# A change to a kernel

A Trainium2 kernel in raw Bass. Each change is traced through the code before it is run; then its result is given, and at the end why.

## The inputs

From the reference program:

~~~python
D_MODEL = 1024
BATCH = 1
SEQ = 1024
DEPTH = 1
DEC_BATCH = 8
DEC_SEQ = 1
PAST_LEN = 2048
PAGE_SIZE = 128
HEAD_DIM = 64
DIL_GROUPS = ((128, 1), (512, 4), (2048, 16))
N_GROUPS = 3
HEADS_PER_GROUP = 4
N_DIL_HEADS = N_GROUPS * HEADS_PER_GROUP
DIL_WIDTH = N_DIL_HEADS * HEAD_DIM
DIL_OUT = HEADS_PER_GROUP * HEAD_DIM
BLOCK = 128
POOL_WINDOWS = (2, 4, 8, 16)
POOL_GROUP = 128
POOL_WIDTH = POOL_GROUP * len(POOL_WINDOWS)
POOL_STATE = max(POOL_WINDOWS) - 1
MEM_LEN = 256
MEM_HEADS = 4
MEM_HEAD_DIM = 128
MEM_WIDTH = MEM_HEADS * MEM_HEAD_DIM
N_BUCKETS = 32
MAX_DISTANCE = 2048
D_FF = 2816
N_BRANCH = 3
IN_COLS = 3 * DIL_WIDTH + POOL_WIDTH + MEM_WIDTH + N_BRANCH * D_MODEL
EPS = 1e-6
NEG_INF = -1e30
kernel_name = "hybrid_dilated_pool_memory_decoder_step"
_drawn_inputs = setup_inputs
def setup_inputs(seed: int = 0) -> dict:
    key = jax.random.key(seed)
    ks = iter(jax.random.split(key, 40))
    f32 = jnp.float32
    def nrm(shape, scale):
        return jax.random.normal(next(ks), shape, f32) * scale
    def gain(shape):
        return 1.0 + nrm(shape, 0.1)
    D = D_MODEL
    inp = {}
    inp["x_prompt"] = nrm((BATCH, SEQ, D), 1.0)
    inp["x_sample"] = nrm((DEC_BATCH, DEC_SEQ, D), 1.0)
    for g, (win, dil) in enumerate(DIL_GROUPS):
        inp["cache_win%d_kv" % g] = nrm((DEPTH, DEC_BATCH, min(win, PAST_LEN), 2, HEADS_PER_GROUP, HEAD_DIM), 1.0)
    inp["state_pool"] = nrm((DEPTH, DEC_BATCH, POOL_STATE, POOL_WIDTH), 1.0)
    inp["cache_mem_kv"] = nrm((DEPTH, DEC_BATCH, MEM_LEN, 2, MEM_HEADS, MEM_HEAD_DIM), 1.0)
    inp["mem_prompt"] = nrm((BATCH, MEM_LEN, D), 1.0)
    inp["rel_bias"] = nrm((N_BUCKETS, N_DIL_HEADS), 0.5)
    inp["g_ffn1"] = gain((DEPTH, D))
    inp["w1_gate"] = nrm((DEPTH, D, D_FF), D ** -0.5)
    inp["w1_up"] = nrm((DEPTH, D, D_FF), D ** -0.5)
    inp["w1_down"] = nrm((DEPTH, D_FF, D), D_FF ** -0.5)
    inp["g_mix"] = gain((DEPTH, D))
    inp["w_in"] = nrm((DEPTH, D, IN_COLS), D ** -0.5)
    inp["w_pool"] = nrm((DEPTH, len(POOL_WINDOWS), POOL_GROUP, POOL_GROUP), POOL_GROUP ** -0.5)
    inp["pool_scale"] = gain((DEPTH, POOL_WIDTH))
    inp["g_mem"] = gain((DEPTH, D))
    inp["w_mem_kv"] = nrm((DEPTH, D, 2 * MEM_WIDTH), D ** -0.5)
    inp["w_oa"] = nrm((DEPTH, DIL_OUT, D), DIL_OUT ** -0.5)
    inp["w_ob"] = nrm((DEPTH, POOL_WIDTH, D), POOL_WIDTH ** -0.5)
    inp["w_oc"] = nrm((DEPTH, MEM_WIDTH, D), MEM_WIDTH ** -0.5)
    inp["w_out"] = nrm((DEPTH, D, D), D ** -0.5)
    inp["g_ffn2"] = gain((DEPTH, D))
    inp["w2_gate"] = nrm((DEPTH, D, D_FF), D ** -0.5)
    inp["w2_up"] = nrm((DEPTH, D, D_FF), D ** -0.5)
    inp["w2_down"] = nrm((DEPTH, D_FF, D), D_FF ** -0.5)
    inp["g_final"] = gain((D,))
    return inp
def setup_inputs(seed=0):
    import zlib
    import numpy as np
    out = dict(_drawn_inputs(seed))
    spreads = {}
    factors = {}
    for name, (base, spread) in spreads.items():
        noise = np.random.default_rng([zlib.crc32(name.encode()), seed]).standard_normal(out[name].shape)
        drawn = base * np.exp(spread * noise) if base else spread * noise
        out[name] = __import__('jax').numpy.asarray(drawn.astype(out[name].dtype))
    for name, factor in factors.items():
        out[name] = (out[name] * factor).astype(out[name].dtype)
    return out
~~~

## The kernel

This version passes the check below. Parts that the changes do not touch are left out, as marked.

~~~python
from contextlib import ExitStack
import numpy as np
import concourse.bass as bass
from concourse import mybir
F32 = mybir.dt.float32
F32R = mybir.dt.float32r
ALU = mybir.AluOpType
ACT = mybir.ActivationFunctionType
AX_X = mybir.AxisListType.X
P = 128
D = 1024
SEQ = 1024
NS = 8
T = SEQ + NS
KD = D // P
CHUNKS = ((0, 352), (352, 352), (704, 328))
NCH = len(CHUNKS)
CH = CHUNKS[0][1]
TB = SEQ // P
# ... lines 20 to 25 left out
    def __init__(self, eng, sem, base=0):
        self.eng, self.sem, self.base, self.n = eng, sem, base, 0
# ... lines 28 to 32 left out
def clear_semaphores(nc):
    nc.clear_and_free_semaphores(SEMS)
    SEMS.clear()
    nc.all_engine_barrier()
class Stage:
    def __init__(self, nc, name):
        self.nc, self.name, self.ctx = nc, name, ExitStack()
# ... lines 40 to 43 left out
    def sbuf(self, name, shape, dt=F32):
        return self.ctx.enter_context(self.nc.sbuf_tensor(f"{self.name}_{name}", shape, dt))
    def sem(self, name):
        sem = self.nc.alloc_semaphore(f"{self.name}_{name}")
        SEMS.append(sem)
        return sem
    def block(self):
        return self.ctx.enter_context(self.nc.Block())
def chunk(c):
    return slice(CHUNKS[c][0], CHUNKS[c][0] + CHUNKS[c][1])
def width(c):
    return slice(0, CHUNKS[c][1])
class Stream:
    def __init__(self, nc, ctx):
        self.raw = ctx.enter_context(nc.sbuf_tensor("stream_raw", [P, KD, 2 * P], F32))
        self.high, self.low = ([ctx.enter_context(nc.sbuf_tensor(f"stream_{part}{t}", [P, KD, P], F32R))
                                for t in range(2)] for part in ("high", "low"))
        self.arrived = nc.alloc_semaphore("stream_arrived")
        self.rounded = nc.alloc_semaphore("stream_rounded")
        self.split = nc.alloc_semaphore("stream_split")
        self.base = 0
    def load(self, sp, n, w, col, i=None):
# ... lines 66 to 82 left out
    def __init__(self, st, m, which):
        self.m, self.which = m, which
        self.high = st.sem("part_high")
        self.low = st.sem("part_low")
    def gain(self, k):
        return self.m.gain[:, self.which * KD + k:self.which * KD + k + 1]
    def scalar_high(self, act, k, c):
        act.activation(self.m.uh[:, k, chunk(c)], self.m.x[:, k, chunk(c)], ACT.Copy,
                       scale=self.gain(k)).then_inc(self.high, 1)
    def vector_low(self, dve, count, k, c):
        dve.wait_ge(self.high, count)
        dve.scalar_tensor_tensor(self.m.ul[:, k, chunk(c)], self.m.x[:, k, chunk(c)], self.gain(k),
                                 self.m.uh[:, k, chunk(c)].bitcast(F32), ALU.mult, ALU.subtract).then_inc(self.low, 1)
def load_tokens(nc, m, i, gains, first):
    with Stage(nc, "load") as st:
# ... lines 98 to 104 left out
        rows = st.sbuf("table", [NG * HG, NG, 384])
        parts = Parts(st, m, G_FFN1)
# ... lines 107 to 112 left out
        taken = st.sem("taken")
        ones_set = st.sem("ones_set")
        squared = st.sem("squared")
        shifted = st.sem("shifted")
        rooted = st.sem("rooted")
# ... lines 118 to 122 left out
        m.bias_stored = st.sem("stored")
        block = st.block()
# ... lines 125 to 182 left out
        def _(act):
            def square(s):
                b = order_b[s]
                act.wait_ge(tok_in[b], 16)
                if s >= 2:
                    act.wait_ge(squared, s - 1)
                act.activation(junk[0:size(b), s % 2, :], tok[0:size(b), b, :], ACT.Square,
                               accum_out=stat[0:size(b), 0, b:b + 1]).then_inc(squared, 1)
            def root(s):
                b = order_b[s]
# ... lines 193 to 199 stand in the diff
            for b in range(TB):
                square(b + 1)
                root(b)
                if b == 3:
# ... lines 204 to 211 stand in the diff
            act.wait_ge(spread, TB + 1)
# ... lines 213 to 216 left out
        def _(dve):
# ... lines 218 to 231 left out
            def low(c, half):
                for k in range(4 * half, 4 * half + 4):
                    parts.vector_low(dve, KD * c + k + 1, k, c)
# ... lines 235 to 242 left out
            for b in range(TB):
                diagonal(b)
                for half in range(2):
                    n = 2 * b + half
                    dve.wait_ge(turned, n + 1)
                    dve.tensor_copy(m.x[:, 4 * half:4 * half + 4, b * P:(b + 1) * P],
                                    m.ps[:, 1 + n % 4, :].rearrange("p (k t) -> p k t", k=4)).then_inc(taken, 1)
# ... lines 250 to 259 stand in the diff
            dve.wait_ge(ones_set, 2)
            dve.tensor_copy(rows[:, :, 127:127 + REACH + 1],
                            m.ps[0:NG * HG, 7, 0:NG * (REACH + 1)].rearrange("h (g r) -> h g r", g=NG)).then_inc(bias_taken, 1)
# ... lines 263 to 286 stand in the diff
class Norm:
    def __init__(self, st, m, which, banks):
        self.m, self.banks = m, banks
        self.parts = Parts(st, m, which)
        self.sq = st.sbuf("sq", [P, 2, CH])
        self.ssum = st.sbuf("ssum", [P, T])
        self.squared = st.sem("squared")
        self.summed = st.sem("summed")
# ... lines 295 to 309 stand in the diff
        if self.banks[c] in self.banks[:c]:
            pe.wait_ge(self.rooted, self.banks.index(self.banks[c]) + 1)
        pe.matmul(self.m.ps[:, self.banks[c], width(c)], self.m.mean[:, :], self.ssum[:, chunk(c)],
                  start=True, stop=True).then_inc(self.meaned, 1)
    def scalar_root(self, act, c):
        act.wait_ge(self.meaned, c + 1)
        act.activation(self.m.rstd[:, chunk(c)], self.m.ps[:, self.banks[c], width(c)], ACT.Sqrt,
                       bias=self.m.eps[:, :]).then_inc(self.rooted, 1)
    def vector_invert(self, dve, c):
        dve.wait_ge(self.rooted, c + 1)
        dve.reciprocal(self.m.rstd[:, chunk(c)], self.m.rstd[:, chunk(c)]).then_inc(self.inverted, 1)
# ... lines 321 to 323 left out
DOWN_UNITS = NCH * KD
# ... lines 325 to 328 left out
def ffn(nc, m, name, w_gate, w_up, w_down, rest, next_norm, then):
    with Stage(nc, name) as st:
# ... lines 331 to 336 left out
        hid_h = st.sbuf("hid_h", [P, 2, T], F32R)
# ... lines 338 to 344 stand in the diff
        up_split = st.sem("up_split")
# ... lines 346 to 354 left out
        block = st.block()
        stream, base = m.stream, m.stream.base
        wg = w_gate.rearrange("a (k p) f -> p (a k) f", p=P)
# ... lines 358 to 363 stand in the diff
                sp.dma_start(raw_up[:, :, :], wu[:, :, bass.ts(i, 2 * P)]).then_inc(up_in, 16)
# ... lines 365 to 377 left out
        def _(pe):
            def pair(i, last_pair):
                for n in range(GU_UNITS):
# ... lines 381 to 388 stand in the diff
# ... lines 389 to 412 left out
        def _(act):
# ... lines 414 to 436 left out
            if norm:
# ... lines 438 to 447 stand in the diff
# ... lines 448 to 452 left out
# ... lines 453 to 460 stand in the diff
                if more:
                    low_up(i + 1, t)
# ... lines 463 to 469 stand in the diff
# ... lines 470 to 486 left out
                for n in range(DOWN_UNITS):
                    c, o = divmod(n, KD)
                    dve.wait_ge(down_done, i * DOWN_UNITS + (n + 1))
                    dve.scalar_tensor_tensor(m.x[:, o, chunk(c)], m.ps[:, 4 + n % 4, width(c)], 0.5, m.x[:, o, chunk(c)],
                                             ALU.mult, ALU.add).then_inc(down_added, 1)
                    if n == KD - 1 and (more or not norm):
                        low(i, 1, more)
# ... lines 494 to 510 stand in the diff
# ... lines 511 to 516 left out
        squared = st.sem("squared")
        shifted = st.sem("shifted")
        rooted = st.sem("rooted")
# ... lines 520 to 522 left out
        block = st.block()
# ... lines 524 to 529 left out
        def _(pe):
            for b in range(BLOCKS):
                if b >= 4:
                    pe.wait_ge(normed, b - 3)
                for k in range(KD):
                    last = pe.transpose(m.ps[rows(b), 2 * (b % 4) + k // 4, (k % 4) * P:(k % 4 + 1) * P],
                                        m.x[:, k, b * P:min((b + 1) * P, T)], m.ident[:, :])
                last.then_inc(turned, 1)
        @block.scalar
        def _(act):
            def square(b):
                act.wait_ge(turned, b + 1)
                if b >= 2:
                    act.wait_ge(squared, b - 1)
                act.activation(junk[rows(b), b % 2, :], flat(b), ACT.Square,
                               accum_out=stat[rows(b), 0, b:b + 1]).then_inc(squared, 1)
            square(0)
            for b in range(BLOCKS):
                if b + 1 < BLOCKS:
                    square(b + 1)
                act.wait_ge(shifted, b + 1)
                act.activation(stat[rows(b), 1, b:b + 1], stat[rows(b), 1, b:b + 1], ACT.Sqrt).then_inc(rooted, 1)
# ... lines 552 to 568 left out
        def _(sp):
            sp.dma_start(gain[:, :], g_final.partition_broadcast(P)).then_inc(gain_in, 16)
            for b in range(TB):
                sp.wait_ge(normed, b + 1)
                sp.dma_start(yp[:, b, :], tok[:, b, :]).then_inc(out_done, 16)
            sp.wait_ge(normed, BLOCKS)
            sp.dma_start(y_sample.rearrange("n a d -> (n a) d"), tok[0:NS, TB, :]).then_inc(out_done, 16)
            sp.wait_ge(out_done, 16 * BLOCKS)
GROUPS = ((128, 1), (512, 4), (2048, 16))
NG = len(GROUPS)
HG = 4
DH = 64
# ... lines 581 to 584 left out
MH = 4
MEM = 256
# ... lines 587 to 592 left out
RES = GW + 2 * HG
class Product:
    def __init__(self, st, m, w, cols, pairs, then, banks=2 * NCH):
        self.banks = banks
        self.m, self.w, self.cols, self.pairs, self.then = m, w, cols, pairs, then
        self.base = m.stream.base
        self.done = st.sem("product_done")
# ... lines 600 to 611 stand in the diff
                    pe.wait_ge(ready, c * KD + (k + 1))
                last = product(pe, self.m.ps[:, n % self.banks, width(c)], stream.high[t][:, k, :], stream.low[t][:, k, :],
                               self.m.uh[:, k, chunk(c)], self.m.ul[:, k, chunk(c)], k == 0, k == KD - 1)
# ... lines 615 to 623 stand in the diff
    def scalar(self, act):
        with act.Fori(0, self.pairs) as i:
            for t in range(2):
                self.scalar_next(act, i, t)
    def vector_start(self, dve):
        dve.sem_inc(self.taken, self.banks)
    def vector_pair(self, dve, i, take, after=None):
        for n in range(2 * NCH):
            t, c = divmod(n, NCH)
            dve.wait_ge(self.done, i * (2 * NCH) + (n + 1))
            take(dve, i, t, c, self.m.ps[:, n % self.banks, width(c)]).then_inc(self.taken, 1)
            if c == NCH - 1:
# ... lines 636 to 650 stand in the diff
        self.m.stream.base += self.pairs
# ... lines 652 to 656 left out
def attention(nc, m, g, w_in, new_kv, then, side_job=None, rest=None):
# ... lines 658 to 660 left out
    with Stage(nc, f"att{g}") as st:
        qkv = st.sbuf("qkv", [P, 6, T])
        with Stage(nc, f"qkv{g}") as pt:
# ... lines 664 to 678 left out
            def _(sp):
                proj.load(sp)
            @block.tensor
            def _(pe):
# ... lines 683 to 689 stand in the diff
                    rest.scalar(act)
                if side:
                    side.scalar(act, proj)
                else:
# ... lines 694 to 705 stand in the diff
                    side.gpsimd(gp)
# ... lines 707 to 710 left out
# ... lines 711 to 718 stand in the diff
# ... lines 719 to 729 left out
        stored = st.sem("stored")
        block = st.block()
# ... lines 732 to 737 stand in the diff
        def _(sp):
# ... lines 739 to 744 left out
            for b in range(TB):
                for part in range(max(1, P // length)):
# ... lines 747 to 749 left out
                    if t_first >= SEQ - kept or g == 2:
# ... lines 751 to 753 left out
                        dst = kv_out.rearrange("(l r) c -> r l c", r=dil)[r, l0 - (SEQ - kept) // dil:l0 - (SEQ - kept) // dil + rows, :]
                        sp.dma_start(dst, kv[part * rows:(part + 1) * rows, b, :]).then_inc(stored, 16)
            for b in range(TB):
                sp.wait_ge(res_taken, b + 1)
                for part in range(max(1, P // length)):
# ... lines 759 to 766 stand in the diff
# ... lines 767 to 816 left out
        def _(act):
            def exps(b):
# ... lines 819 to 822 left out
# ... lines 823 to 828 stand in the diff
# ... lines 829 to 835 left out
        def _(dve):
# ... lines 837 to 845 left out
            def soft(b):
# ... lines 847 to 851 left out
                dve.scalar_tensor_tensor(logit[:, b % 2, :, w], src[:, :, w], DH ** -0.5, bias[:, :, w], ALU.mult,
                                         ALU.add).then_inc(logits, 1)
                dve.wait_ge(logits, b + 1)
                dve.tensor_reduce(res[:, b, GW + HG:GW + 2 * HG], logit[:, b % 2, :, w], AX_X,
                                  ALU.max).then_inc(maxed, 1)
# ... lines 857 to 862 stand in the diff
# ... lines 863 to 883 left out
        self.kt = st.sbuf("kt", [P, MH, MEM])
# ... lines 885 to 890 left out
        self.squared = st.sem("squared")
        self.shifted = st.sem("shifted")
        self.rooted = st.sem("rooted")
# ... lines 894 to 898 left out
        self.taken = st.sem("taken")
        self.kt_done = st.sem("kt_done")
        self.kt_taken = st.sem("kt_taken")
        self.stored = st.sem("stored")
# ... lines 903 to 979 left out
def merge(nc, m, name, branch, first, w_in, w_o, bh, bl, kt, then, late, side_job=None):
# ... lines 981 to 998 left out
        block = st.block()
        units = 2 * NCH
        pairs = KD // 2
# ... lines 1002 to 1052 left out
            def high(i, t):
                if t == 0:
                    act.wait_ge(o_in, (i + 1) * 16)
                act.activation(o_h[t][:, :, :], raw_o[:, :, t * P:(t + 1) * P], ACT.Copy).then_inc(o_high, 1)
# ... lines 1057 to 1082 left out
            def low(i, t):
                dve.wait_ge(o_high, i * 2 + (t + 1))
                dve.tensor_tensor(o_l[t][:, :, :], raw_o[:, :, t * P:(t + 1) * P], o_h[t][:, :, :].bitcast(F32),
                                  ALU.subtract).then_inc(o_split, 1)
# ... lines 1087 to 1131 left out
            def _(gp):
                side.gpsimd(gp)
        stream.base += pairs
def mix_out(nc, m, w_out, next_norm, then):
    with Stage(nc, "mix_out") as st:
        pairs = KD // 2
        proj = Product(st, m, w_out, lambda i: i * (2 * P), pairs, then)
        norm = Norm(st, m, next_norm, (6, 7, 6))
        mix_high = st.sem("mix_high")
        mix_low = st.sem("mix_low")
        block = st.block()
        units = 2 * NCH
# ... lines 1144 to 1146 left out
        def _(sp):
            proj.load(sp)
        @block.tensor
        def _(pe):
            def mean(n):
                if n > NCH:
                    norm.tensor_mean(pe, n - NCH - 1, (pairs - 1) * units + n)
            proj.tensor_pair(pe, 0, ready=mix_low)
            with pe.Fori(1, pairs - 1) as i:
                proj.tensor_pair(pe, i)
            proj.tensor_pair(pe, pairs - 1, after=mean)
            norm.tensor_mean(pe, NCH - 1, pairs * units)
# ... lines 1159 to 1179 left out
        def _(dve):
            proj.vector_start(dve)
            for n in range(NCH * KD):
                c, k = divmod(n, KD)
# ... lines 1184 to 1208 stand in the diff
def pool_values(nc, m, z, w_in, then, caches, new_kv):
    rows = NS * HG
    with Stage(nc, "samp") as st:
        proj = Product(st, m, w_in, lambda i: i * (2 * P) + Z_COL, NPOOL // 2, then, banks=NCH)
# ... lines 1213 to 1227 left out
        stored = st.sem("stored")
# ... lines 1229 to 1245 left out
        block = st.block()
# ... lines 1247 to 1254 left out
        def _(sp):
# ... lines 1256 to 1261 left out
            for g in range(NG):
                dst = new_kv[g].rearrange("a n t c h e -> (a n t) c (h e)")
                for side in range(2):
                    sp.dma_start(dst[:, side, :], tok[:, (1 + side) * QKV + g * GW:(1 + side) * QKV + (g + 1) * GW]
                                 ).then_inc(stored, 16)
            sp.wait_ge(new_scored, 1)
            with nc.allow_non_contiguous_dma(reason="96 scores"):
                for g in range(NG):
                    sp.dma_start(m.new_scores[:, :, g], new_score[:, g, :]).then_inc(new_out, 16)
# ... lines 1271 to 1276 stand in the diff
                if u == 0:
# ... lines 1278 to 1281 left out
                if 1 <= u <= 4:
                    pe.wait_ge(tok_taken, 5)
                    for n in range(2 * (u - 1), 2 * u):
                        if n >= 2:
                            pe.wait_ge(multiplied, n - 1)
                        for g in range(NG):
# ... lines 1288 to 1307 stand in the diff
                            v = 2 * QKV + g * GW + c * P
                            pe.matmul(m.ps[:, 5 + c, 0:rows], tok[:, v:v + P], new_p[:, g, :], start=g == 0, stop=False,
# ... lines 1310 to 1319 left out
        def _(dve):
            order = Count(dve, own)
            def beside(u):
# ... lines 1323 to 1342 left out
                if u == 5:
# ... lines 1344 to 1351 left out
                    new = new_score[:, :, :].rearrange("n g h -> n (g h)")
# ... lines 1353 to 1366 stand in the diff
                    dve.wait_ge(normal, 1)
                    for g in range(NG):
# ... lines 1369 to 1375 stand in the diff
                    dve.tensor_copy(new_p[:, :, :], m.ps[0:NS, 4, 0:NG * rows].rearrange("p (g r) -> p g r", g=NG)
                                    ).then_inc(cols_taken, 1)
                if u == 11:
                    dve.wait_ge(weighed, 1)
                    for c in range(2):
                        for half in range(2):
# ... lines 1382 to 1399 stand in the diff
        hist = st.sbuf("hist", [NS * HIST, POOL_W])
# ... lines 1401 to 1406 left out
        part = st.sbuf("part", [P, TB, NG, RES])
# ... lines 1408 to 1416 left out
        taken = st.sem("taken")
        own = st.sem("own")
        ready = st.sem("ready")
# ... lines 1420 to 1423 left out
        summed = st.sem("summed")
        att_turned = st.sem("att_turned")
        att_copied = st.sem("att_copied")
        stored = st.sem("stored")
        block = st.block()
# ... lines 1429 to 1434 left out
        def _(gp):
# ... lines 1436 to 1441 stand in the diff
            gp.dma_start(new_pool_sample.rearrange("a n r c -> (a n r) c"), zstok[:, :]).then_inc(stored, 16)
            for k in range(NPOOL):
                gp.wait_ge(copied, NCH * (k + 1))
                gp.dma_start(m.pool_out[:, k, :], z[:, k, PAD:PAD + SEQ]).then_inc(stored, 16)
            gp.wait_ge(att_copied, 4)
            gp.dma_start(m.att_out, attended).then_inc(stored, 16)
            gp.wait_ge(stored, 16 * (3 + NPOOL))
        @block.sync
        def _(sp):
            proj.load(sp)
        @block.tensor
        def _(pe):
            def map_group(k):
                pe.wait_ge(ready, k + 1)
                for c in range(NCH):
                    n = k * NCH + c
                    if n >= 5:
                        pe.wait_ge(copied, n - 4)
                    pe.matmul(map_bank(n), w[:, k, :], z[:, k, PAD + CHUNKS[c][0]:PAD + CHUNKS[c][0] + CHUNKS[c][1]],
                              start=True, stop=True).then_inc(mapped, 1)
            def beside(u):
                if u == 0:
# ... lines 1464 to 1467 left out
                    for k in range(NPOOL):
# ... lines 1469 to 1477 stand in the diff
# ... lines 1478 to 1484 left out
        def _(act):
            def copy_group(k):
                act.wait_ge(mapped, NCH * (k + 1))
# ... lines 1488 to 1499 stand in the diff
# ... lines 1500 to 1509 left out
        def _(dve):
# ... lines 1511 to 1528 left out
            def beside(u):
# ... lines 1530 to 1568 left out
                if u == 6:
# ... lines 1570 to 1584 stand in the diff
        stat = st.sbuf("stat", [P, 2, 4, MH])
# ... lines 1586 to 1595 left out
        stored = st.sem("stored")
# ... lines 1597 to 1603 stand in the diff
                sp.dma_start(m.mem_out[:, :, b * P:(b + 1) * P], q[:, :, b * P:(b + 1) * P]).then_inc(stored, 16)
            sp.wait_ge(stored, 16 * TB)
# ... lines 1606 to 1810 left out
def decoder_step(nc, i, o):
    SEMS.clear()
    m = Memory()
    with ExitStack() as ctx:
        def sb(name, shape, dt=F32):
            return ctx.enter_context(nc.sbuf_tensor(name, shape, dt))
# ... lines 1817 to 1837 left out
        m.mem_kt = nc.dram_tensor("mem_kt", (P, MH, MEM), F32).ap()
# ... lines 1839 to 1843 left out
        w_in = i["w_in"].rearrange("a (k p) f -> p (a k) f", p=P)
        w_out = i["w_out"].rearrange("a (k p) f -> p (a k) f", p=P)
        w_o = [i[n].rearrange("a (k p) f -> p (a k) f", p=P) for n in ("w_oa", "w_ob", "w_oc")]
        def gates(branch):
            return w_in, GATE_COL + branch * D
# ... lines 1849 to 1868 stand in the diff
                    (1, "b", NPOOL, gates(0), (m.pool_out, m.s_pool[:, :, :]), None),
                    (0, "a", 2, gates(2), (m.att_out, m.s_att[:, :, :]), lambda st: SampleMemory(st, m, i["cache_mem_kv"])),
# ... lines 1871 to 1886 left out
    for g, (_, dil) in enumerate(GROUPS):
# ... lines 1888 to 1916 left out
~~~

## The check

Each version is built for the chip and then run in the instruction-level simulator with its race detector on. The run must end, and the outputs must be finite and agree with the reference within bounds. A version can fail by a data race, a semaphore race, a deadlock, NaN or inf, wrong values, a read of memory that it has not written, or a refusal by the build. The simulator fills memory that was never written with NaN and refuses most reads of bytes that still belong to an earlier tile.

## Change 1, to the kernel above

~~~diff
--- before.py
+++ after.py
@@ -193,7 +193,7 @@
                 act.wait_ge(shifted, s + 1)
                 act.activation(stat[0:size(b), 1, b:b + 1], stat[0:size(b), 1, b:b + 1], ACT.Sqrt).then_inc(rooted, 1)
             def high(c, half):
-                act.wait_ge(taken, 2 * (3, 6)[c])
+                act.wait_ge(taken, 2 * 3)
                 for k in range(4 * half, 4 * half + 4):
                     parts.scalar_high(act, k, c)
             square(0)
@@ -204,8 +204,6 @@
                     act.wait_ge(small_taken, 2)
                 if b in (3, 4):
                     high(0, b - 3)
-                if b in (6, 7):
-                    high(1, b - 6)
             root(TB)
             for t in range(2):
                 m.stream.split_high(act, 0, t)
@@ -250,10 +248,7 @@
                 shift(b + 1)
                 if b in (4, 5):
                     low(0, b - 4)
-                if b == 7:
-                    low(1, 0)
             diagonal(TB)
-            low(1, 1)
             for t in range(2):
                 m.stream.split_low(dve, 0, t)
             dve.wait_ge(bias_made, 1)
@@ -263,24 +258,26 @@
             for g in range(NG):
                 dve.tensor_copy(m.cache_bias[:, g, :], m.ps[:, 7, 400 + 16 * g + HG * g:400 + 16 * g + HG * g + HG])
             dve.tensor_copy(m.new_bias[:, :], m.ps[0:NS, 7, 448:448 + NG * HG])
-    return Rest(parts)
+    return Rest(parts, 1)
 class Rest:
-    def __init__(self, parts=None, norm=None, roots=NCH):
-        self.parts, self.norm, self.roots = parts, norm, roots
-    def tensor(self, pe):
-        if self.parts:
-            pe.wait_ge(self.parts.low, NCH * KD)
+    def __init__(self, parts, parts_from, norm=None, roots_from=NCH):
+        self.parts, self.parts_from, self.norm, self.roots_from = parts, parts_from, norm, roots_from
+    def tensor(self, pe, c):
+        if c >= self.parts_from:
+            pe.wait_ge(self.parts.low, (c + 1) * KD)
+        if self.norm and c == NCH - 1:
+            pe.wait_ge(self.norm.rooted, NCH)
     def scalar(self, act):
-        if self.parts:
+        for c in range(self.parts_from, NCH):
             for k in range(KD):
-                self.parts.scalar_high(act, k, NCH - 1)
-        for c in range(self.roots, NCH):
+                self.parts.scalar_high(act, k, c)
+        for c in range(self.roots_from, NCH):
             self.norm.scalar_root(act, c)
     def vector(self, dve):
-        if self.parts:
+        for c in range(self.parts_from, NCH):
             for k in range(KD):
-                self.parts.vector_low(dve, KD * (NCH - 1) + k + 1, k, NCH - 1)
-        for c in range(self.roots, NCH):
+                self.parts.vector_low(dve, KD * c + k + 1, k, c)
+        for c in range(self.roots_from, NCH):
             self.norm.vector_invert(dve, c)
         if self.norm:
             dve.wait_ge(self.norm.inverted, NCH)
@@ -295,15 +292,15 @@
         self.meaned = st.sem("meaned")
         self.rooted = st.sem("rooted")
         self.inverted = st.sem("inverted")
-    def vector_clear(self, dve):
-        dve.memset(self.ssum[:, :], 0.0).then_inc(self.summed, 2)
+    def pool_clear(self, gp):
+        gp.memset(self.ssum[:, :], 0.0).then_inc(self.summed, 2)
     def scalar_square(self, act, count, parity, x, c):
         act.wait_ge(self.summed, count + 1)
         act.activation(self.sq[:, parity, width(c)], x, ACT.Square).then_inc(self.squared, 1)
-    def vector_sum(self, dve, count, parity, c):
-        dve.wait_ge(self.squared, count + 1)
-        dve.wait_ge(self.summed, count + 2)
-        dve.tensor_tensor(self.ssum[:, chunk(c)], self.ssum[:, chunk(c)], self.sq[:, parity, width(c)],
+    def add(self, engine, count, parity, c):
+        engine.wait_ge(self.squared, count + 1)
+        engine.wait_ge(self.summed, count + 2)
+        engine.tensor_tensor(self.ssum[:, chunk(c)], self.ssum[:, chunk(c)], self.sq[:, parity, width(c)],
                           ALU.add).then_inc(self.summed, 1)
     def tensor_mean(self, pe, c, count):
         pe.wait_ge(self.summed, count + 2)
@@ -338,7 +335,7 @@
         hid_l = st.sbuf("hid_l", [P, 2, T], F32R)
         silu = st.sbuf("silu", [P, 2, CH])
         up = st.sbuf("up", [P, CH])
-        norm = Norm(st, m, next_norm, (0, 2, 6)) if next_norm is not None else None
+        norm = Norm(st, m, next_norm, (0, 3, 6)) if next_norm is not None else None
         up_in = st.sem("up_in")
         d_in = st.sem("d_in")
         up_high = st.sem("up_high")
@@ -358,6 +355,7 @@
         wu = w_up.rearrange("a (k p) f -> p (a k) f", p=P)
         wd = w_down.rearrange("a (t p) d -> p (a t) d", p=P)
         LAST = PAIRS - 1
+        LATE = (NCH - 1) * KD
         @block.sync
         def _(sp):
             def load_up(i):
@@ -381,8 +379,7 @@
                     t, c = divmod(n, NCH)
                     if c == 0:
                         pe.wait_ge(stream.split, (base + i) * 2 + (t + 1))
-                    if c == NCH - 1:
-                        rest.tensor(pe)
+                    rest.tensor(pe, c)
                     pe.wait_ge(hid_done, i * GU_UNITS + (n + 1))
                     for side, w_h, w_l in ((0, stream.high[t], stream.low[t]), (1, up_h[t], up_l[t])):
                         if side == 1 and c == 0:
@@ -438,10 +435,11 @@
                 for n in range(DOWN_UNITS):
                     c, o = divmod(n, KD)
                     act.wait_ge(down_added, LAST * DOWN_UNITS + (n + 5))
-                    norm.parts.scalar_high(act, o, c)
                     norm.scalar_square(act, n, n % 2, m.x[:, o, chunk(c)], c)
-                    if c and o == 6:
-                        norm.scalar_root(act, c - 1)
+                    if n < LATE:
+                        norm.parts.scalar_high(act, o, c)
+                    if c == 1 and o == 6:
+                        norm.scalar_root(act, 0)
         @block.vector
         def _(dve):
             def low_up(i, t):
@@ -453,8 +451,6 @@
             low_up(0, 0)
             rest.vector(dve)
             low_up(0, 1)
-            if norm:
-                norm.vector_clear(dve)
             def low(i, t, more):
                 if more or then is not None:
                     stream.split_low(dve, base + i + 1, t)
@@ -463,7 +459,6 @@
             def norm_tile(n):
                 c, o = divmod(n, KD)
                 norm.parts.vector_low(dve, n + 1, o, c)
-                norm.vector_sum(dve, n, n % 2, c)
             def pair(i, more):
                 dve.wait_ge(d_high, i + 1)
                 dve.tensor_tensor(d_l[:, :, :], raw_d[:, :, :], d_h[:, :, :].bitcast(F32),
@@ -494,17 +489,25 @@
                     if not more and norm:
                         if n == 0:
                             low(i, 1, more)
-                        else:
+                        elif n <= LATE:
                             norm_tile(n - 1)
-                        if c and o == 7:
-                            norm.vector_invert(dve, c - 1)
+                        if n > LATE:
+                            norm.add(dve, n - 1, (n - 1) % 2, NCH - 1)
+                        if c == 1 and o == 7:
+                            norm.vector_invert(dve, 0)
             with dve.Fori(0, LAST) as i:
                 pair(i, True)
             pair(LAST, False)
             if norm:
-                norm_tile(DOWN_UNITS - 1)
+                norm.add(dve, DOWN_UNITS - 1, (DOWN_UNITS - 1) % 2, NCH - 1)
+        if norm:
+            @block.gpsimd
+            def _(gp):
+                norm.pool_clear(gp)
+                for n in range(LATE):
+                    norm.add(gp, n, n % 2, n // KD)
         stream.base += PAIRS
-    return Rest(norm=norm, roots=NCH - 1) if norm else None
+    return Rest(norm.parts, NCH - 1, norm, 1) if norm else None
 def final(nc, m, g_final, y_prompt, y_sample):
     BLOCKS = TB + 1
     with Stage(nc, "final") as st:
@@ -600,12 +603,14 @@
         self.taken = st.sem("product_taken")
     def load(self, sp):
         self.m.stream.load_all(sp, self.pairs, self.w, self.cols, self.then)
-    def tensor_pair(self, pe, i, ready=None, after=None):
+    def tensor_pair(self, pe, i, ready=None, after=None, rest=None):
         stream = self.m.stream
         for n in range(2 * NCH):
             t, c = divmod(n, NCH)
             if c == 0:
                 pe.wait_ge(stream.split, (self.base + i) * 2 + (t + 1))
+            if rest is not None:
+                rest.tensor(pe, c)
             pe.wait_ge(self.taken, i * (2 * NCH) + (n + 1))
             for k in range(KD):
                 if ready is not None and t == 0:
@@ -615,9 +620,9 @@
             last.then_inc(self.done, 1)
             if after is not None:
                 after(n)
-    def tensor(self, pe):
+    def tensor(self, pe, rest=None):
         with pe.Fori(0, self.pairs) as i:
-            self.tensor_pair(pe, i)
+            self.tensor_pair(pe, i, rest=rest)
     def scalar_next(self, act, i, t):
         act.wait_ge(self.done, i * (2 * NCH) + (t + 1) * NCH)
         self.m.stream.split_high(act, self.base + i + 1, t)
@@ -636,15 +641,16 @@
                 self.m.stream.split_low(dve, self.base + i + 1, t)
             if after is not None:
                 after(n)
-    def vector(self, dve, take):
+    def vector(self, dve, take, rest=None):
         self.vector_start(dve)
+        if rest is not None:
+            rest.vector(dve)
         with dve.Fori(0, self.pairs) as i:
             self.vector_pair(dve, i, take)
     def tensor_beside(self, pe, beside):
         for i in range(self.pairs):
             self.tensor_pair(pe, i, after=lambda n: beside(i * (2 * NCH) + n))
     def vector_beside(self, dve, take, beside):
-        self.vector_start(dve)
         for i in range(self.pairs):
             self.vector_pair(dve, i, take, after=lambda n: beside(i * (2 * NCH) + n))
     def close(self):
@@ -683,7 +689,7 @@
                 if side:
                     proj.tensor_beside(pe, lambda u: side.tensor(pe, u))
                 else:
-                    proj.tensor(pe)
+                    proj.tensor(pe, rest)
             @block.scalar
             def _(act):
                 if rest:
@@ -694,12 +700,11 @@
                     proj.scalar(act)
             @block.vector
             def _(dve):
-                if rest:
-                    rest.vector(dve)
                 if side:
+                    proj.vector_start(dve)
                     proj.vector_beside(dve, take, lambda u: side.vector(dve, u))
                 else:
-                    proj.vector(dve, take)
+                    proj.vector(dve, take, rest)
             if side:
                 @block.gpsimd
                 def _(gp):
@@ -711,8 +716,8 @@
         falling = logit[:, 1, :, :]
         prob = st.sbuf("prob", [P, 2, HG, 2 * P])
         turned = st.sbuf("turned", [P, 2, 2, HG, P])
+        neg = st.sbuf("neg", [P, 2, HG])
         res = st.sbuf("res", [P, TB, RES])
-        neg = st.sbuf("neg", [P, 2, HG])
         bias_in = st.sem("bias_in")
         bias_ready = st.sem("bias_ready")
         kv_turned = st.sem("kv_turned")
@@ -732,6 +737,7 @@
         head_at = [2 * (i % 2) + i // 2 for i in range(HG)]
         def seen(b):
             return slice(0 if blocks[b][1] else P, 2 * P)
+        res_before = 16 * m.res_out
         kv_out = new_kv.rearrange("a n t c h d -> (a n t) (c h d)")
         kept = kv_out.shape[0]
         @block.sync
@@ -759,8 +765,8 @@
                     rows = min(P, length)
                     r, l0 = divmod(b * P + part * rows, length)
                     dst = m.group_out.rearrange("(l r) g c -> r l g c", r=dil)[r, l0:l0 + rows, g, :]
-                    n_out += 1
-                    sp.dma_start(dst, res[part * rows:(part + 1) * rows, b, :]).then_inc(stored, 16)
+                    m.res_out += 1
+                    sp.dma_start(dst, res[part * rows:(part + 1) * rows, b, :]).then_inc(m.res_stored, 16)
             sp.wait_ge(stored, 16 * n_out)
         @block.tensor
         def _(pe):
@@ -823,6 +829,8 @@
                 for i in range(HG):
                     act.activation(prob[:, b % 2, i, w], logit[:, b % 2, i, w], ACT.Exp, bias=neg[:, b % 2, i:i + 1],
                                    accum_out=res[:, b, GW + i:GW + i + 1]).then_inc(exped, 1)
+            if g:
+                act.wait_ge(m.res_stored, res_before)
             exps(0)
             for b in range(TB):
                 if b + 1 < TB:
@@ -857,6 +865,8 @@
                 dve.wait_ge(maxed, b + 1)
                 dve.tensor_scalar(neg[:, b % 2, :], res[:, b, GW + HG:GW + 2 * HG], -1.0, None,
                                   ALU.mult).then_inc(negated, 1)
+            if g:
+                dve.wait_ge(m.res_stored, res_before)
             soft(0)
             for b in range(TB):
                 if b + 1 < TB:
@@ -1184,25 +1194,28 @@
                 dve.wait_ge(mix_high, n + 1)
                 dve.tensor_tensor(m.ul[:, k, chunk(c)], m.mix[:, k, chunk(c)], m.uh[:, k, chunk(c)].bitcast(F32),
                                   ALU.subtract).then_inc(mix_low, 1)
-            norm.vector_clear(dve)
             def add(dve, i, t, c, src):
                 x = tile_of_x(i, t, c)
                 return dve.tensor_tensor(x, x, src, ALU.add)
             def pair(i, last):
                 def norm_tile(n):
                     t, c = divmod(n, NCH)
-                    norm.vector_sum(dve, i * units + n, n % 2, c)
                     if last and t == 1 and c < NCH - 1:
                         for k in range(KD):
                             norm.parts.vector_low(dve, KD * c + k + 1, k, c)
-                        if c:
-                            norm.vector_invert(dve, c - 1)
                 proj.vector_pair(dve, i, add, norm_tile)
             with dve.Fori(0, pairs - 1) as i:
                 pair(i, False)
             pair(pairs - 1, True)
+            norm.vector_invert(dve, 0)
+        @block.gpsimd
+        def _(gp):
+            norm.pool_clear(gp)
+            with gp.Fori(0, pairs) as i:
+                for n in range(units):
+                    norm.add(gp, i * units + n, n % 2, n % NCH)
         proj.close()
-    return Rest(norm.parts, norm, 1)
+    return Rest(norm.parts, NCH - 1, norm, 1)
 POOL_WINDOWS = (2, 4, 8, 16)
 HIST = 15
 PAD = 16
@@ -1271,6 +1284,7 @@
                 sp.wait_ge(new_out, 16 * NG)
                 sp.dma_start(prob[:, :, REACH], m.new_scores.rearrange("n h g -> (n h) g")).then_inc(new_back, 16)
             sp.wait_ge(stored, 16 * 2 * NG)
+            sp.wait_ge(m.res_stored, 16 * m.res_out)
         @block.tensor
         def _(pe):
             def beside(u):
@@ -1288,20 +1302,20 @@
                             last = pe.matmul(spread_queries(n, g), m.ident[0:NS, n:n + 1].to_broadcast([NS, P]),
                                              tok[:, g * GW:(g + 1) * GW], start=True, stop=True)
                         last.then_inc(spread, 1)
-                if u == 6:
+                if u == 7:
                     pe.wait_ge(logits, 1)
                     for g in range(NG):
                         last = pe.transpose(m.ps[0:rows, 7, g * P:(g + 1) * P],
                                             score[:, g, :, :].rearrange("p n h -> p (n h)"), m.ident[:, :])
                     last.then_inc(rowed, 1)
-                if u == 9:
+                if u == 10:
                     pe.wait_ge(normal, 2)
                     pe.wait_ge(own_of_in, 16)
                     for g in range(NG):
                         pe.transpose(m.ps[:, 3, g * rows:(g + 1) * rows], prob[:, g, 0:REACH], m.ident[0:rows, 0:rows])
                     pe.matmul(m.ps[0:NS, 4, 0:NG * rows], own_of[:, :], diag[:, :, :].rearrange("p g r -> p (g r)"),
                               start=True, stop=True).then_inc(coled, 1)
-                if u == 10:
+                if u == 11:
                     pe.wait_ge(cols_taken, 2)
                     for c in range(2):
                         for g in range(NG):
@@ -1353,14 +1367,14 @@
                     order.then_wait(dve.tensor_reduce(new, new_prod.rearrange("n (s d) -> n s d", d=DH), AX_X, ALU.add))
                     dve.scalar_tensor_tensor(new, new, DH ** -0.5, m.new_bias[:, :], ALU.mult,
                                              ALU.add).then_inc(new_scored, 1)
-                if u == 7:
+                if u == 8:
                     dve.wait_ge(rowed, 1)
                     order.then_wait(dve.tensor_copy(prob[:, :, 0:REACH],
                                                     m.ps[0:rows, 7, 0:NG * P].rearrange("p (g r) -> p g r", g=NG)))
                     dve.wait_ge(new_back, 16)
                     order.then_wait(dve.tensor_reduce(small[:, 0:1], flat, AX_X, ALU.max))
                     dve.tensor_scalar(small[:, 1:2], small[:, 0:1], -1.0, None, ALU.mult).then_inc(maxed, 1)
-                if u == 8:
+                if u == 9:
                     dve.wait_ge(exped, 1)
                     order.then_wait(dve.reciprocal(small[:, 3:4], small[:, 2:3]))
                     dve.tensor_scalar(flat, flat, small[:, 3:4], None, ALU.mult).then_inc(normal, 1)
@@ -1369,7 +1383,7 @@
                         ins = dve.tensor_scalar(diag[:, g, :], m.ident[0:rows, 0:rows], prob[:, g, REACH:REACH + 1],
                                                 None, ALU.mult)
                     ins.then_inc(normal, 1)
-                if u == 9:
+                if u == 10:
                     dve.wait_ge(coled, 1)
                     dve.tensor_copy(p_cols[:, :, :], m.ps[:, 3, 0:NG * rows].rearrange("p (g r) -> p g r", g=NG)
                                     ).then_inc(cols_taken, 1)
@@ -1382,18 +1396,21 @@
                             part = slice(half * DH, (half + 1) * DH)
                             src = m.ps[part, 5 + c, 0:rows].rearrange("p (n h) -> p h n", h=HG)[:, 2 * c + half, :]
                             dve.tensor_copy(m.s_att[part, c, :], src)
+            proj.vector_start(dve)
+            dve.wait_ge(m.res_stored, 16 * m.res_out)
             dve.memset(z[:, :, 0:PAD], 0.0).then_inc(cleared, 1)
             proj.vector_beside(dve, take, beside)
         @block.scalar
         def _(act):
             for t in range(2):
                 proj.scalar_next(act, 0, t)
+            proj.scalar_next(act, 1, 0)
             act.wait_ge(maxed, 1)
             act.activation(flat, flat, ACT.Exp, bias=small[:, 1:2], accum_out=small[:, 2:3]).then_inc(exped, 1)
-            for t in range(2):
-                proj.scalar_next(act, 1, t)
+            proj.scalar_next(act, 1, 1)
         proj.close()
-def memory_queries(nc, m, q, z, w_in, then, state_pool, w_pool, new_pool_prompt, new_pool_sample):
+def memory_queries(nc, m, q, z, w_in, then, kt, kt_in, state_pool, w_pool, new_pool_prompt,
+                   new_pool_sample):
     with Stage(nc, "qm") as st:
         proj = Product(st, m, w_in, lambda i: i * (2 * P) + QM_COL, MH // 2, then, banks=NCH)
         sums = st.sbuf("sums", [P, 2, PAD + SEQ])
@@ -1436,6 +1453,7 @@
             gp.dma_start(hist[:, :], state_pool.rearrange("a n r c -> (a n r) c")).then_inc(pool_in, 16)
             gp.dma_start(w[:, :, :], w_pool.rearrange("a g c d -> c (a g) d")).then_inc(pool_in, 16)
             gp.dma_start(inv[:, :, :], m.inv_in).then_inc(pool_in, 16)
+            gp.dma_start(kt[:, :, :], m.mem_kt).then_inc(kt_in, 16)
             gp.dma_start(part[:, :, :, :], m.group_out.rearrange("(b p) g c -> p b g c", p=P)).then_inc(part_in, 16)
             gp.wait_ge(taken, 2)
             gp.dma_start(new_pool_prompt.rearrange("a n r c -> (a n r) c"), ztok[:, :]).then_inc(stored, 16)
@@ -1469,9 +1487,9 @@
                         last = pe.transpose(m.ps[:, 5, k * NS * HIST:(k + 1) * NS * HIST], hist[:, k * P:(k + 1) * P],
                                             m.ident[0:NS * HIST, 0:NS * HIST])
                     last.then_inc(turned, 1)
-                if u in (1, 2, 4, 5):
-                    map_group((1, 2, 4, 5).index(u))
-                if u == 8:
+                if u in (2, 3, 5, 6):
+                    map_group((2, 3, 5, 6).index(u))
+                if u == 9:
                     pe.wait_ge(summed, 1)
                     pe.wait_ge(copied, NCH * NPOOL)
                     for n in range(4):
@@ -1488,12 +1506,12 @@
                 for c in range(NCH):
                     act.activation(z[:, k, PAD + CHUNKS[c][0]:PAD + CHUNKS[c][0] + CHUNKS[c][1]], map_bank(k * NCH + c),
                                    ACT.Copy, scale=m.gain[:, GAIN_ROWS + k:GAIN_ROWS + k + 1]).then_inc(copied, 1)
+            proj.scalar_next(act, 0, 0)
             copy_group(0)
-            proj.scalar_next(act, 0, 0)
             copy_group(1)
-            copy_group(2)
             act.wait_ge(shifted, NG)
             act.activation(fall[:, :, :, :], fall[:, :, :, :], ACT.Exp).then_inc(exped, 1)
+            copy_group(2)
             proj.scalar_next(act, 0, 1)
             copy_group(3)
             proj.scalar_next(act, 1, 0)
@@ -1570,15 +1588,14 @@
                     order.then_wait(dve.tensor_tensor(whole, whole, part[:, :, 1, 0:GW], ALU.add))
                 if u == 7:
                     dve.tensor_tensor(whole, whole, part[:, :, 2, 0:GW], ALU.add).then_inc(summed, 1)
+            proj.vector_start(dve)
             proj.vector_beside(dve, take, beside)
         proj.close()
-def memory_attention(nc, m, q):
+def memory_attention(nc, m, q, kt, kt_in):
     MT = MEM // P
     scale = P ** -0.5
     with Stage(nc, "mematt") as st:
         v = st.sbuf("v", [P, MT, MEM_W])
-        kt = st.sbuf("kt", [P, MH, MEM])
-        kt_in = st.sem("kt_in")
         v_in = st.sem("v_in")
         prob = st.sbuf("prob", [P, 2, MH, MEM])
         turned_p = st.sbuf("turned_p", [P, 2, MT, MH, P])
@@ -1597,7 +1614,6 @@
         block = st.block()
         @block.sync
         def _(sp):
-            sp.dma_start(kt[:, :, :], m.mem_kt).then_inc(kt_in, 16)
             sp.dma_start(v[:, :, :], m.mem_v).then_inc(v_in, 16)
             for b in range(TB):
                 sp.wait_ge(res_taken, b + 1)
@@ -1849,20 +1865,23 @@
         w_gate1, w_gate2 = (i[n].rearrange("a (k p) f -> p (a k) f", p=P) for n in ("w1_gate", "w2_gate"))
         rest = load_tokens(nc, m, i, gains, (w_gate1, 0))
         rest = ffn(nc, m, "ffn1", i["w1_gate"], i["w1_up"], i["w1_down"], rest, G_MIX, (w_in, 0))
+        m.res_stored = nc.alloc_semaphore("res_stored")
+        m.res_out = 0
         for g in range(NG):
             keys = (lambda st: MemoryKeys(st, nc, m, i["mem_prompt"], i["w_mem_kv"], o["new_mem_kv_prompt"])) if g == 1 else None
             attention(nc, m, g, w_in, o[f"new_win{g}_kv_prompt"], (w_in, (g + 1) * GW if g + 1 < NG else Z_COL), keys,
                       rest if g == 0 else None)
-        clear_semaphores(nc)
         with Stage(nc, "queries") as queries:
             with nc.sbuf_tensor("z", [P, NPOOL, PAD + T], F32, side="right") as z:
                 pool_values(nc, m, z, w_in, (w_in, QM_COL), [i[f"cache_win{g}_kv"] for g in range(NG)],
                             [o[f"new_win{g}_kv_sample"] for g in range(NG)])
+                clear_semaphores(nc)
                 q = queries.sbuf("q", [P, MH, T])
-                memory_queries(nc, m, q, z, w_in, gates(1), i["state_pool"], i["w_pool"], o["new_pool_prompt"],
+                kt = queries.sbuf("kt", [P, MH, MEM])
+                kt_in = queries.sem("kt_in")
+                memory_queries(nc, m, q, z, w_in, gates(1), kt, kt_in, i["state_pool"], i["w_pool"], o["new_pool_prompt"],
                                o["new_pool_sample"])
-            memory_attention(nc, m, q)
-        clear_semaphores(nc)
+            memory_attention(nc, m, q, kt, kt_in)
         with nc.sbuf_tensor("mix", [P, KD, T], F32, side="right") as mix:
             m.mix = mix
             for branch, name, kt, then, late, job in (
~~~

### Trace

1. The hunks in diff order.
- `load_tokens` act: `high` waits `taken` 6; the chunk 1 high parts leave. DVE: `low(1, ...)` leaves.
- `Rest` gains `parts_from`, `roots_from` and a per-chunk `tensor(pe, c)`; load returns `Rest(parts, 1)`.
- `Norm`: the clear goes to gpsimd; `vector_sum` becomes `add(engine, ...)`.
- `ffn`: norm banks (0, 3, 6), `LATE` = 16, chunk 2 parts and roots 1 and 2 deferred, adds 0..15 on gpsimd, 16..23 on DVE.
- `Product`: optional `rest`; `vector_start` leaves `vector_beside`.
- `attention`: `neg` before `res`; res stores count on `m.res_stored`; act and DVE wait for it when g > 0.
- `mix_out`: sums on gpsimd, one `vector_invert(dve, 0)` at the end.
- `pool_values`: steps move one u later; waits on `res_stored`; act order changed.
- `memory_queries`: `kt` loaded early; map groups at u = 2, 3, 5, 6; transposes at u = 9; the exp goes before `copy_group(2)`.
- `memory_attention` takes `kt`, `kt_in`. `decoder_step`: clears moved.

2. Are the parts complete before PE reads them in ffn1? Load makes chunk 0: `high` 8, `low` 8. Chunk 0 ends at column 352 and three blocks reach 384, so `taken` 6 suffices. `Rest` then runs c = 1, 2; `vector_low` waits 9..16 and 17..24, matching the scalar increments. PE waits `(c + 1) * KD` = 16 at c = 1 and 24 at c = 2. Chunk 0 was finished in the preceding stage. Closed.

3. The gpsimd chain in ffn. `memset` gives `summed` = 2. Square 0 waits 1, square 1 waits 2, square 2 waits 3 (add 0 finished), so `sq[n%2]` is free. Add n waits `squared` n+1 and `summed` n+2. Gpsimd runs n = 0..15 and leaves `summed` at 18. DVE at n = 16 calls `norm_tile(15)`; at n = 17 it adds 16, waiting `summed` >= 18; at n = 23 it adds 22, and add 23 follows the pair. All 24 adds occur once. Every consecutive add waits for its predecessor, across engines and between Q7 cores too, so no wait can be met by another increment. Operands are SBUF fp32, legal on gpsimd, which touches no PSUM here.

4. Can ffn hang? Act at n = 14 squares, makes high 14, then roots chunk 0, needing `meaned` 1. The mean of chunk 0 needs add 7 by gpsimd, whose squares came earlier. DVE at n = 15 inverts after `norm_tile(14)`, which needs high 15, issued before that root. DVE has then added 16 tiles, and PE may run ahead by the four down banks. PE's mean placement is in left-out lines, unchanged by the diff. No cycle in the printed part.

5. Does deferring root 1 expose its bank? Its mean now sits in bank 3, chunk 2's in bank 6. The next product writes `n % 6`: banks 0, 1, 2, then 3 at n = 3. At n = 2 PE runs `rest.tensor(pe, 2)`, which waits `low` 24 and `rooted` 3. Both act reads are finished before bank 3 is written; bank 6 is outside the product. The Trainium skill's PSUM page makes the bank and quadrant the unit of collision, and simultaneous uses are in different banks. After mix_out, banks 6 and 7 are read in ffn2 before the first down product, which uses 4 + n % 4; `rooted` 3 is waited in the first gate/up round.

6. Does rest deadlock the projection? `vector_start` gives six credits, DVE waits on act's highs and roots, act waits `meaned` 2 and 3, already reached. PE waits at n = 2 for act and DVE only. DVE starts `take` after the inverts. No cycle.

7. mix_out: gpsimd waits `i * 6 + n + 1` on `squared`, with even units, so parity n % 2 holds across the Fori, and n % NCH names the same chunk as c. Mean 0 at n = 4 waits `summed` (pairs-1)*6 + 6, meaning add index +3 finished: chunk 0 at t = 1. The last mean needs bank 6 free and waits `rooted` 1, which act gives. Invert 0 at DVE's end waits `rooted` 1. Closed.

8. res stores. Counts: lengths 1024, 256, 64 give parts 1, 1, 2, so 8 + 8 + 16 = 32 DMAs. `res_before` is 0, 128, 256; the final wait is 512. A group's own stores follow its `res_taken`, after DVE and act work behind their waits, so 128 and 256 can be met only by older groups. The semaphore is outside `SEMS` and is never cleared. The Trainium skill's DMA page says only the full 16 per DMA means landed; these totals include every DMA outstanding.

9. Does anything overwrite `res` while DMAs read it? In the next attention the same stage layout puts `res` at the same place and act and DVE wait before its writers. With `neg` ahead of it, `res` is the last printed buffer here, but lines 719-729 are left out. The inner stage, especially `MemoryKeys` at g = 1, begins after `qkv` and could reach it only if larger than bias, kv, logit, prob and turned together; its sizes are left out. In `samp`, DVE waits 512 before clearing the right-hand `z`; SP's loads there are left out. This stays open. `group_out` is read in `qm` after SP waited 512.

10. pool_values. DVE u = 8 is n = 2 of pair 1: `split_low` needs act's `scalar_next(1, 0)`, which waits `done` 9 and is now issued before `maxed`. DVE then makes `maxed`, act exps, DVE u = 9 makes `normal`. PE u = 10 needs `normal` 2; product 10 needed only takes through 7, and DVE's take 9 needs product 9. DVE u = 10 answers `coled`; PE u = 11 waits `cols_taken` 2. `scalar_next(1, 1)` waits `done` 12, before DVE's last split. No cycle.

11. memory_queries. Act's first `scalar_next` needs `done` 3, met before PE's beside(2). Map n = 5 at u = 3 waits `copied` 1, from group 0. Act copies group 1 after `mapped` 6, exps, then group 2 needs `mapped` 9 from u = 5. DVE's split after take 5 needs act past `copy_group(2)`, so `shifted` 3 and `ready` 3 must come by DVE u = 4. The old order required the same: `ready` 3 was due at PE u = 4, and `shifted` stood before `scalar_next(0, 1)`. Map 11 at u = 6 waits `copied` 7, from group 2. Summing ends at DVE u = 7 and PE reads at u = 9.

12. Every printed user of `vector_beside` now calls `vector_start` first: attention, samp, qm. `kt` is written by the gpsimd DMA, `kt_in` is allocated after the clear, and `memory_attention` receives both names. `kt` adds 4 KiB to qm; that total cannot be formed. Moving the clear past samp lengthens one semaphore span; the total is in left-out lines.

13. No printed line breaks. The riskiest new access is early reuse of the SBUF under `res` by the next stage; the printed guards are `dve.wait_ge(m.res_stored, ...)`, act's twin, and the placement of `res` last. Should it fail, a race from a left-out buffer is likeliest, then a space or semaphore refusal. The forecast is a pass.

Verdict before the run: it passes the check (chance of passing: 77 in 100).

### Result

The version passed the check.

## Why change 1 passed

A near version failed with a data race:

~~~text
RaceCondition: Single-core race (core 0)
WRITE(z) without proper synchronization with prior op READ(att2_res) that updates res_stored to 272, but this WRITE only waited on res_stored >= 256. The prior op is SDMA packets on HWDGE queue of SP (qSPDynamicHW) engines 0,1,2,3,4,5,6,7,8,9,10,11,12,13,14,15 (#111 on engine 0).
Prior Instruction I-4575 :  SP DMACopy wait:S[att2_res_taken]>=1 out=[dt.float32@group_out_set+528:[[12672, 64], [1, 264]]] in=[dt.float32@att2_res_set:[[2112, 64], [1, 264]]] queue=qSPDynamicHW mode=Copy oob_is_err=True cce_op=AluOpType.bypass single_packet=False ant_dge_precooked=False  update:S[res_stored]+=16
[cut]
~~~

From that version to this one:

~~~diff
--- before.py
+++ after.py
@@ -652,5 +652,4 @@
             self.tensor_pair(pe, i, after=lambda n: beside(i * (2 * NCH) + n))
     def vector_beside(self, dve, take, beside):
-        self.vector_start(dve)
         for i in range(self.pairs):
             self.vector_pair(dve, i, take, after=lambda n: beside(i * (2 * NCH) + n))
@@ -703,4 +702,5 @@
             def _(dve):
                 if side:
+                    proj.vector_start(dve)
                     proj.vector_beside(dve, take, lambda u: side.vector(dve, u))
                 else:
@@ -1397,4 +1397,6 @@
                             src = m.ps[part, 5 + c, 0:rows].rearrange("p (n h) -> p h n", h=HG)[:, 2 * c + half, :]
                             dve.tensor_copy(m.s_att[part, c, :], src)
+            proj.vector_start(dve)
+            dve.wait_ge(m.res_stored, 16 * m.res_out)
             dve.memset(z[:, :, 0:PAD], 0.0).then_inc(cleared, 1)
             proj.vector_beside(dve, take, beside)
@@ -1587,4 +1589,5 @@
                 if u == 7:
                     dve.tensor_tensor(whole, whole, part[:, :, 2, 0:GW], ALU.add).then_inc(summed, 1)
+            proj.vector_start(dve)
             proj.vector_beside(dve, take, beside)
         proj.close()
~~~

The weak point is `res` outliving its stage: the attention SP block no longer waits for its result stores before that memory is reused. The counts are 8 + 8 + 16 = 32 stores, so `res_stored` ends at 512. In attention, act and DVE wait for `res_before` (128, then 256) before `exps(0)` and `soft(0)`, the writers of `res`. In `samp`, DVE's `dve.wait_ge(m.res_stored, 16 * m.res_out)` asks for 512 before `dve.memset(z[:, :, 0:PAD], 0.0)`.

The near version lacked that last wait. Its message names WRITE(z) against READ(att2_res): the read belongs to the store that brings `res_stored` to 272, while DVE had waited only for 256, the `res_before` of the third group. So `z` shares bytes with `att2_res`, and 256 covers only the two older groups.

The deciding rule is in the message: a compute write must be ordered after the completion of a prior DMA that reads the same bytes, and a wait for 256 does not cover the store that brings 272. The Trainium skill's DMA page agrees that the full increment marks completion.

The other differing lines only move `vector_start`. In `samp` it now precedes the new wait, so PE's three bank credits do not depend on the stores. In the kernel before the change, `stored` counted these DMAs and `sp.wait_ge(stored, 16 * n_out)` held the stage open until they had landed.

On a chip. No chip run of this version is shown, and a pass in the simulator leaves that open.

The trace in hindsight. The forecast was right. Steps 8 and 9 decided it: the totals 128, 256 and 512, and the DVE wait ahead of the `z` memset. Recounted against the code, the counts and waits hold. Step 1's "clears moved" is inexact: of the two printed `clear_semaphores(nc)` calls, one moves past `pool_values` and the one after `memory_attention` is removed, so the semaphore span that now starts at `memory_queries` also runs on into the mix stages, which step 12 did not count. The message's 272 confirms that the third group's stores start from 256, as step 8 has it. The pass settles, for the simulator, step 9's doubt about the `MemoryKeys` stage and SP's loads in `samp`, and step 12's doubts about space and semaphore count. Step 4 rested on PE's left-out mean placement, and step 11 on left-out `ready` and `shifted` increments. Step 9 foresaw reuse by the next stage, and the near version's message shows that `z` really lies on `att2_res`.

To carry over. When a stage stops waiting for its output DMAs before it closes, find each engine's first write to any later buffer that can share those bytes, and check that it is ordered after a wait for the total including the last group's stores, not the total taken before that group.
